# A change to a kernel

A Trainium2 kernel in Tile for eight cores. Each change is traced through the code before it is run; then its result is given, and at the end why.

## The inputs

From the reference program:

~~~python
D_MODEL = 1024
BATCH = 1
SEQ = 512
DEPTH = 2
CHUNK = 64
EPS = 1e-6
N_EVEN = (DEPTH + 1) // 2
N_ODD = DEPTH // 2
A_WIDTH = 512
A_BLOCKS = 8
A_BLOCK = A_WIDTH // A_BLOCKS
CONV_WIDTH = 4
RG_C = 8.0
B_HEADS = 8
B_HEAD_DIM = 64
B_WIDTH = B_HEADS * B_HEAD_DIM
LEFT_CHUNKS = 8
BAND = LEFT_CHUNKS + 1
REL_CLIP = 256
AB_IN = 2 * A_WIDTH + 3 * B_WIDTH
AB_MIX = A_WIDTH + B_WIDTH
C_HEADS = 8
C_DK = 128
C_DV = 128
C_WIDTH = C_HEADS * C_DK
C_IN = 2 * C_HEADS * C_DK + 2 * C_HEADS * C_DV
N_GROUPS = 4
EXPERTS_PER_GROUP = 8
N_EXPERTS = N_GROUPS * EXPERTS_PER_GROUP
TOP_K = 2
D_EXPERT = 512
MOE_BLOCK = 128
kernel_name = "hybrid_rglru_chunkattn_hgrn2_hmoe"
_drawn_inputs = setup_float32
def setup_float32(seed: int = 0) -> dict:
    key = jax.random.key(0)
    ks = jax.random.split(key, 24)
    def nrm(k, shape, scale):
        return jax.random.normal(k, shape, jnp.float32) * scale
    u = jax.random.uniform(ks[11], (N_EVEN, A_WIDTH), jnp.float32, minval=0.9, maxval=0.999)
    log_a = jnp.log(u) / RG_C
    rg_lambda = log_a - jnp.log(-jnp.expm1(log_a))
    return {
        "x": nrm(ks[0], (BATCH, SEQ, D_MODEL), 1.0),
        "norm_mix_g": 1.0 + nrm(ks[1], (DEPTH, D_MODEL), 0.02),
        "norm_ffn_g": 1.0 + nrm(ks[2], (DEPTH, D_MODEL), 0.02),
        "norm_final_g": 1.0 + nrm(ks[3], (D_MODEL,), 0.02),
        "ab_w_in": nrm(ks[4], (N_EVEN, D_MODEL, AB_IN), D_MODEL ** -0.5),
        "ab_conv_w": nrm(ks[5], (N_EVEN, CONV_WIDTH, A_WIDTH), CONV_WIDTH ** -0.5),
        "ab_conv_b": nrm(ks[6], (N_EVEN, A_WIDTH), 0.01),
        "rg_w_a": nrm(ks[7], (N_EVEN, A_BLOCKS, A_BLOCK, A_BLOCK), A_BLOCK ** -0.5),
        "rg_b_a": nrm(ks[8], (N_EVEN, A_WIDTH), 0.01),
        "rg_w_x": nrm(ks[9], (N_EVEN, A_BLOCKS, A_BLOCK, A_BLOCK), A_BLOCK ** -0.5),
        "rg_b_x": nrm(ks[10], (N_EVEN, A_WIDTH), 0.01),
        "rg_lambda": rg_lambda,
        "attn_rel_bias": nrm(ks[12], (N_EVEN, B_HEADS, 2 * REL_CLIP + 1), 0.1),
        "ab_w_out": nrm(ks[13], (N_EVEN, AB_MIX, D_MODEL), AB_MIX ** -0.5),
        "c_w_in": nrm(ks[14], (N_ODD, D_MODEL, C_IN), D_MODEL ** -0.5),
        "c_lb_logits": nrm(ks[15], (N_ODD + 1, C_WIDTH), 0.5),
        "c_norm_g": 1.0 + nrm(ks[16], (N_ODD, C_HEADS * C_DV), 0.02),
        "c_w_out": nrm(ks[17], (N_ODD, C_HEADS * C_DV, D_MODEL), (C_HEADS * C_DV) ** -0.5),
        "moe_router_group": nrm(ks[18], (DEPTH, D_MODEL, N_GROUPS), D_MODEL ** -0.5),
        "moe_router_expert": nrm(ks[19], (DEPTH, D_MODEL, N_EXPERTS), D_MODEL ** -0.5),
        "moe_w_gate": nrm(ks[20], (DEPTH, N_EXPERTS, D_MODEL, D_EXPERT), D_MODEL ** -0.5),
        "moe_w_up": nrm(ks[21], (DEPTH, N_EXPERTS, D_MODEL, D_EXPERT), D_MODEL ** -0.5),
        "moe_w_down": nrm(ks[22], (DEPTH, N_EXPERTS, D_EXPERT, D_MODEL), D_EXPERT ** -0.5),
    }
def setup_float32(seed=0):
    import zlib
    import numpy as np
    out = dict(_drawn_inputs(seed))
    spreads = {}
    factors = {'norm_final_g': 8.991, 'rg_b_a': 22.563, 'rg_b_x': 5.039, 'c_norm_g': 3.296}
    for name, (base, spread) in spreads.items():
        noise = np.random.default_rng([zlib.crc32(name.encode()), seed]).standard_normal(out[name].shape)
        drawn = base * np.exp(spread * noise) if base else spread * noise
        out[name] = __import__('jax').numpy.asarray(drawn.astype(out[name].dtype))
    for name, factor in factors.items():
        out[name] = (out[name] * factor).astype(out[name].dtype)
    return out
def setup_inputs():
    return {k: jnp.asarray(v).astype(jnp.bfloat16) for k, v in setup_float32(0).items()}
~~~

## The kernel

This version passes the check below. Parts that the changes do not touch are left out, as marked.

~~~python
import contextlib
import ml_dtypes
import numpy as np
import concourse.bass as bass
from concourse import mybir
from concourse.kernels.custom_comms import mesh
BF = mybir.dt.bfloat16
F32 = mybir.dt.float32
FR = mybir.dt.float32r
U8 = mybir.dt.uint8
I32 = mybir.dt.int32
ACT = mybir.ActivationFunctionType
OP = mybir.AluOpType
AX = mybir.AxisListType
G = [list(range(8))]
C8 = ("core_a", "core_b", "hbm")
CAP = 64
EPS = 1e-6
OVERFLOW = True
PACE = (2, 4, 3, 0)
def input_shard_spec():
    return {
# ... lines 23 to 29 left out
        "attn_rel_bias": (None, C8, None),
        "ab_w_out": (None, None, C8),
        "c_lb_logits": (None, C8),
        "c_norm_g": (None, C8),
        "c_w_out": (None, None, C8),
        "moe_router_group": (None, C8, None),
        "moe_router_expert": (None, C8, None),
        "moe_w_gate": (None, C8, None, None),
        "moe_w_up": (None, C8, None, None),
        "moe_w_down": (None, C8, None, None),
    }
def const_table():
    p = np.arange(128)[:, None]
    f = np.arange(128)[None, :]
    ident = (p == f)
    anti = (p + f == 127)
    tri = (p < f)
    iota = np.broadcast_to(np.arange(1, CAP + 1)[None, :], (128, CAP))
    causal = (p <= f)
    tokpt = np.broadcast_to(np.stack([np.tile(p + 1, (1, 4)), np.broadcast_to(np.arange(4)[None, :], (128, 4))], axis=2).reshape(128, 8), (128, 8))
    return np.ascontiguousarray(np.concatenate([ident, anti, tri, causal, iota, tokpt], axis=1).astype(ml_dtypes.bfloat16))
def kernel(tc, ins, outs):
    with contextlib.ExitStack() as es:
        Kernel(tc, ins, outs, es).run()
class Kernel:
    def __init__(self, tc, ins, outs, es):
        self.tc, self.nc, self.ins, self.out = tc, tc.nc, ins, outs[0]
        self.cp = es.enter_context(tc.sbuf_pool(name="cp", bufs=1))
        self.wp = es.enter_context(tc.sbuf_pool(name="wp", bufs=4))
        self.ps = es.enter_context(tc.psum_pool(name="ps", bufs=8))
    def bank(self, shape, dt=F32):
        return self.ps.tile(shape, dt, name="bank", tag="bank")
    @contextlib.contextmanager
    def exchange(self, *outs):
        with self.tc.collective(replica_groups=G, shared_outs=list(outs), sems=len(outs)) as cc:
            sems = list(cc.sems)
            def send(dst, src, **pattern):
                sem = sems.pop(0)
                inc = cc.remote_dma_broadcast_einops(dst, src, remote_sem=sem, **(pattern or {"repeat": "R p f -> S p R f"}))
                cc.wait_inc(sem, inc, acquire=[dst])
            yield send
    def table(self, name):
        return self.nc.scalar.preload_act_table_set(name)
    def after(self, inst, gate):
        info = mybir.DependencyInfo(mybir.DependencyClass.Sync, mybir.DependencyReason.DATA)
        self.tc.add_manual_dep(inst.ins, gate.ins.name, info, reason="pace")
    def run(self):
        with self.tc.manual_schedule(engines={mybir.EngineType.Activation}):
            self.body()
    def body(self):
        with self.stage("m0"):
            self.load_early()
            self.prep()
            mix = self.mixer0()
        with self.stage("e0"):
            h = self.moe(0, mix)
        with self.stage("m1"):
            mix = self.mixer1(h)
        with self.stage("e1"):
            self.moe(1, mix)
    @contextlib.contextmanager
    def stage(self, name):
        with self.tc.sbuf_pool(name=name, bufs=1, reuse_waits="tile") as self.sp:
            yield
    def load_early(self):
        nc, ins, cp, sp = self.nc, self.ins, self.cp, self.sp
        self.wif = sp.tile([128, 8, 320], FR, name="wif", tag="wif")
        self.xn = [sp.tile([128, 1024], BF, name="xn%d" % t, tag="x%d" % t) for t in range(4)]
        xv = ins["x"][0].rearrange("(t p) d -> p t d", p=128)
        tab = const_table()
        self.cb = cp.tile([128, tab.shape[1]], BF, name="cb")
# ... lines 101 to 103 left out
        self.rowsA = sp.tile([32, 128], BF, name="rowsA")
# ... lines 105 to 107 left out
        ext = sp.tile([1, 640], BF, name="ext")
# ... lines 109 to 112 left out
        self.wi = sp.tile([128, 8, 320], BF, name="wi", tag="wi")
# ... lines 114 to 122 left out
        self.wgb = sp.tile([64, 2, 64], BF, name="wgb")
# ... lines 124 to 126 left out
        extd = nc.dram_tensor("extd", [1, 640], BF)
        g.dma_start(out=extd[:, :], in_=ext[:])
        self.toep = sp.tile([128, 512], BF, name="toep")
        src = extd[0:1, 0:512]
        g.dma_start(out=self.toep[:], in_=bass.AP(src.tensor, src.offset, [[1, 128], [1, 512]]))
        self.rowsB = cp.tile([64, 128], BF, name="rowsB")
# ... lines 133 to 137 left out
        self.wr = cp.tile([128, 2, 36], BF, name="wr")
# ... lines 139 to 143 left out
        self.wo = [cp.tile([128, 8, 128], BF, name="wo%d" % l) for l in range(2)]
        self.wc = cp.tile([128, 8, 512], BF, name="wc")
        self.gfin = cp.tile([128, 128], BF, name="gfin")
# ... lines 147 to 155 left out
    def piece(self, dst, src):
        self.pieces.append((dst, src))
    def expert_pieces(self, l, es=(0, 1, 2, 3)):
        ins, wp = self.ins, self.wp
        for e in es:
            wg = wp.tile([128, 8, 512], BF, name="wg")
            wu = wp.tile([128, 8, 512], BF, name="wu")
            wd = wp.tile([128, 4, 1024], BF, name="wd")
            for w, name in ((wg, "moe_w_gate"), (wu, "moe_w_up"), (wd, "moe_w_down")):
                v = ins[name][l, e].rearrange("(k p) f -> p k f", p=128)
                n = v.shape[1] // 2
                for h in range(2):
                    self.piece(w[:, h * n:(h + 1) * n, :], v[:, h * n:(h + 1) * n, :])
            self.wexp.append((wg, wu, wd))
    def fetch(self, n, gate=None):
        for _ in range(min(n, len(self.pieces))):
            dst, src = self.pieces.pop(0)
            d = self.nc.sync.dma_start(out=dst, in_=src)
            if gate is not None:
                self.after(d, gate)
    def prep(self):
        nc, cp, sp = self.nc, self.cp, self.sp
        cb = self.cb
        self.table("natural_log_exp_and_others")
        self.idb, self.anti, self.tri, self.iota = cb[:, 0:128], cb[:, 128:256], cb[:, 256:384], cb[:, 512:512 + CAP]
        self.hGh = [cp.tile([128, 8, 256], BF, name="hGh%d" % h) for h in range(2)]
        self.mixG = cp.tile([128, 2, 8, 256], BF, name="mixG")
        self.lgG = [cp.tile([128, 8, 74], F32, name="lgG%d" % h) for h in range(2)]
        self.onesb = cp.tile([128, 128], BF, name="onesb")
        nc.vector.memset(self.onesb[:], 1.0)
        self.tokpt = cb[:, 512 + CAP:520 + CAP].rearrange("p (t a) -> p t a", a=2)
        self.iotok = cp.tile([128, 512], F32, name="iotok")
        nc.gpsimd.memset(self.iotok[:], 1.0)
        nc.vector.tensor_tensor_scan(self.iotok[:], self.iotok[:], self.iotok[:], 0.0, OP.mult, OP.add)
        self.eps = cp.tile([128, 1], F32, name="eps")
        nc.vector.memset(self.eps[:], EPS)
        self.idf = cp.tile([128, 128], F32, name="idf")
        nc.gpsimd.tensor_copy(self.idf[:], self.idb)
        self.causal_i = cp.tile([128, 128], I32, name="ci")
        nc.gpsimd.tensor_copy(self.causal_i[:], cb[:, 384:512])
        self.va = sp.tile([128, 32], F32, name="va")
    def prep_gates(self):
        nc, sp, va = self.nc, self.sp, self.va
        t = sp.tile([64, 8], F32, name="lamt")
# ... lines 200 to 216 left out
        self.c8 = sp.tile([64, 2], F32, name="c8")
        v.tensor_scalar(self.c8[:, 0:1], t[:, 6:7], 4.0, None, OP.mult)
        v.tensor_scalar(self.c8[:, 1:2], t[:, 6:7], -4.0, None, OP.mult)
        self.hb = sp.tile([128, 1], F32, name="hb")
        v.tensor_scalar(self.hb[:], va[:, 14:15], 0.5, None, OP.mult)
        self.dconv = sp.tile([64, 4, 2, 64], FR, name="dconv")
        for j in range(4):
            v.tensor_scalar(self.dconv[:, j], self.idf[0:64, 0:64].unsqueeze(1).to_broadcast([64, 2, 64]), va[0:64, 8 + j:9 + j], None, OP.mult)
        self.wgr = sp.tile([64, 128], FR, name="wgr")
        v.tensor_copy(self.wgr[:], self.wgb[:].rearrange("p a b -> p (a b)"))
    def prep_late(self):
# ... lines 228 to 230 left out
        vec = cp.tile([128, 64], F32, name="vec")
        self.vec = vec
        nc.vector.tensor_copy(vec[:], pv[:])
        self.wrf = cp.tile([128, 2, 36], F32, name="wrf")
        for l in range(2):
            nc.vector.tensor_scalar(self.wrf[:, l, :], self.wr[:, l, :], vec[:, bass.ds(self.vpid + 8 * l, 1)], None, OP.mult)
        lt = cp.tile([128, 8], F32, name="lbt")
# ... lines 238 to 246 left out
        self.gmix = cp.tile([128, 1], F32, name="gmix")
        nc.vector.tensor_copy(self.gmix[:], vec[:, bass.ds(self.vpid + 16, 1)])
    def rstd_of(self, ss, n, name):
        nc = self.nc
        o = self.cp.tile([128, n], F32, name="rstd_" + name)
        nc.scalar.activation(o[:], ss, ACT.Ln, scale=1.0 / 1024, bias=self.eps[:])
        nc.scalar.activation(o[:], o[:], ACT.Exp, scale=-0.5)
        return o
    def warm(self, n, gate=None):
        pw = self.bank([128, 480])
        for _ in range(n):
            i = self.nc.tensor.matmul(pw[:], lhsT=self.idb, rhs=self.cb[:, 0:480], start=True, stop=True)
            if gate is not None:
                info = mybir.DependencyInfo(mybir.DependencyClass.NoSync, mybir.DependencyReason.DATA)
                self.tc.add_manual_dep(i.ins, gate.ins.name, info, reason="order")
    def bcast_rows(self, rstd):
        nc, sp = self.nc, self.sp
        hl = sp.tile([128, 2, 4], BF, name="rhl")
# ... lines 265 to 271 left out
        rb = sp.tile([128, 512], F32, name="rb")
        nc.scalar.copy(rb[:], pb[:])
        return rb
    def mixer0(self):
        nc, sp, va = self.nc, self.sp, self.va
        ss = sp.tile([128, 4], F32, name="ss0")
        junk = sp.tile([128, 1024], BF, name="junk", tag="junk")
        xT = sp.tile([128, 8, 512], FR, name="xT")
        for t in range(4):
            nc.scalar.activation(junk[:], self.xn[t][:], ACT.Square, accum_out=ss[:, t:t + 1])
            for h in range(2):
# ... lines 283 to 286 left out
                o = xT[:, h * 4:h * 4 + 4, t * 128:(t + 1) * 128]
                if h and t:
                    nc.scalar.copy(o, pt[:])
                else:
                    nc.vector.tensor_copy(o, pt[:])
        self.warm(15)
# ... lines 293 to 310 left out
        xa = sp.tile([64, 515], FR, name="xa", tag="xa")
# ... lines 312 to 314 left out
        ga = sp.tile([64, 512], F32, name="ga", tag="ga")
        nc.vector.tensor_tensor(ga[:], zA[64:128, :], rb[64:128, :], OP.mult)
        gel = sp.tile([64, 512], F32, name="gel")
# ... lines 318 to 323 left out
        qT = sp.tile([64, 512], FR, name="qT", tag="x0")
        kT = sp.tile([64, 512], FR, name="kT", tag="x1")
        nc.vector.scalar_tensor_tensor(qT[:], zB[0:64, :], 0.125, rb[0:64, :], OP.mult, OP.mult)
        nc.vector.tensor_tensor(kT[:], zB[64:128, :], rb[64:128, :], OP.mult)
        xc = sp.tile([128, 512], FR, name="xc", tag="x2")
# ... lines 329 to 332 left out
        th = sp.tile([128, 512], F32, name="th", tag="x3")
        nc.scalar.activation(th[:], pr[:], ACT.Tanh, scale=0.5, bias=self.hb[:])
        tt = sp.tile([64, 512], F32, name="ttanh", tag="ttanh")
        nc.scalar.activation(tt[:], th[0:64, :], ACT.Tanh, scale=self.c8[:, 1:2], bias=self.c8[:, 1:2])
        self.table("natural_log_exp_and_others")
        td = sp.tile([128, 128], BF, name="td")
# ... lines 339 to 341 left out
        vT = sp.tile([64, 512], BF, name="vT", tag="junk")
# ... lines 343 to 346 left out
        v = sp.tile([128, 4, 64], BF, name="v")
        nc.vector.tensor_copy(v[:], pvt[:])
        pSs = []
        for t in range(4):
            L = (t + 1) * 128
            pS = self.bank([128, 512])
            nc.tensor.matmul(pS[:, 0:L], lhsT=qT[:, t * 128:L], rhs=kT[:, 0:L], start=True, stop=False, skip_group_check=True)
            for k in range(t + 1):
                tp = td[:] if k == t else self.toep[:, (t - k) * 128:(t - k + 1) * 128]
                nc.tensor.matmul(pS[:, k * 128:(k + 1) * 128], lhsT=tp, rhs=self.anti, start=False, stop=k == t, skip_group_check=True)
            pSs.append(pS)
        a = sp.tile([64, 512], F32, name="a")
        l1 = sp.tile([64, 512], F32, name="l1", tag="wif")
        l2 = sp.tile([64, 512], F32, name="l2", tag="junk")
        ix = sp.tile([64, 512], F32, name="ix", tag="xa")
        hs = sp.tile([64, 512], F32, name="hs", tag="ga")
        mix = [self.cp.tile([128, 256], BF, name="mix%d" % h) for h in range(2)]
        P = sp.tile([128, 4, 512], BF, name="P", tag="wi")
        mx = sp.tile([128, 4, 4], F32, name="mx")
        py = self.bank([128, 512])
        for t in range(4):
            nc.vector.tensor_reduce(mx[:, t, 0:1], pSs[t][:, 0:(t + 1) * 128], AX.X, OP.max, negate=True)
        def exp_of(t):
            L = (t + 1) * 128
            nc.scalar.activation(P[:, t, 0:L], pSs[t][:, 0:L], ACT.Exp, bias=mx[:, t, 0:1], accum_out=mx[:, t, 1:2])
        def attend(t):
            L = (t + 1) * 128
            nc.vector.reciprocal(mx[:, t, 2:3], mx[:, t, 1:2])
            nc.vector.tensor_scalar(P[:, t, 0:L], P[:, t, 0:L], mx[:, t, 2:3], None, OP.mult)
            pT = self.bank([128, 4, 128], BF)
            for k in range(t + 1):
                nc.tensor.transpose(pT[:, k, :], P[:, t, k * 128:(k + 1) * 128], self.idb)
            PT = sp.tile([128, 4, 128], BF, name="PT", bufs=2)
            nc.vector.tensor_copy(PT[:, 0:t + 1, :], pT[:, 0:t + 1, :])
            for k in range(t + 1):
                self.last_mm = nc.tensor.matmul(py[64:128, t * 128:L], lhsT=v[:, k, :], rhs=PT[:, k, :], start=k == 0, stop=k == t)
# ... lines 383 to 395 left out
        for h in range(2):
            sl = slice(h * 256, h * 256 + 256)
            if h == 0:
                nc.vector.tensor_tensor_scan(hs[:, sl], a[:, sl], ix[:, sl], 0.0, OP.mult, OP.add)
            else:
                nc.vector.tensor_tensor_scan(hs[:, sl], a[:, sl], ix[:, sl], hs[:, 255:256], OP.mult, OP.add)
                attend(2)
# ... lines 403 to 406 left out
        xres = self.cp.tile([128, 512], F32, name="xres", tag="xres")
        nc.gpsimd.tensor_copy(xres[:].unsqueeze(1), xT[:].bitcast(F32)[:, bass.ds(nc.gpsimd.partition_id(), 1), :])
        return mix, xres
    def moe(self, l, arg):
        nc, tc, cp, sp = self.nc, self.tc, self.cp, self.sp
        last = l == 1
        mix, res = arg
        self.es2 = contextlib.ExitStack()
        hp = [self.bank([128, 256]) for _ in range(2)]
        hT = cp.tile([128, 512], F32, name="hT", tag="hT")
        mixG = [self.mixG[:, h] for h in range(2)]
        sq = cp.tile([128, 512], BF, name="sq")
        lgG, hGh, rstd = self.lgG, self.hGh, []
        lt = cp.tile([128, 4, 37], F32, name="lt")
        lgs = [cp.tile([128, 74], F32, name="lgs%d" % h) for h in range(2)]
        hb = [cp.tile([128, 2, 128], BF, name="hb%d" % h) for h in range(2)]
        hn = cp.tile([128, 512], F32, name="hn32", tag="xres") if last else None
        PEV = {mybir.EngineType.PE, mybir.EngineType.DVE}
        with self.exchange(*mixG) as send:
            for h in range(2):
                send(mixG[h], mix[h][:])
        self.warm(6, self.last_mm)
        with tc.manual_schedule(engines=PEV), self.exchange(lgG[0][:], lgG[1][:], hGh[0][:], hGh[1][:]) as send:
            for h in range(2):
                sl = slice(h * 256, h * 256 + 256)
                for r in range(8):
                    i = nc.tensor.matmul(hp[h][:], lhsT=self.wo[l][:, r, :], rhs=mixG[h][:, r, :], start=r == 0, stop=r == 7)
                    if h == 0 and r == 0:
                        self.fetch(2, i)
                nc.vector.tensor_tensor(hT[:, sl], hp[h][:], res[:, sl], OP.add)
                lg = self.bank([128, 2, 37])
                nc.scalar.activation(sq[:, sl], hT[:, sl], ACT.Square)
                for t in range(2):
                    s2 = slice(h * 256 + t * 128, h * 256 + t * 128 + 128)
                    nc.tensor.matmul(lg[:, t, 0:36], lhsT=hT[:, s2], rhs=self.wrf[:, l, :], start=True, stop=True)
                for t in range(2):
                    s2 = slice(h * 256 + t * 128, h * 256 + t * 128 + 128)
                    nc.tensor.matmul(lg[:, t, 36:37], lhsT=sq[:, s2], rhs=self.onesb[:, 0:1], start=True, stop=True)
                nc.vector.tensor_copy(lgs[h][:], lg[:].rearrange("p t c -> p (t c)"))
                send(lgG[h][:], lgs[h][:])
            pn = self.bank([128, 512])
            for t in range(4):
                s2 = slice(t * 128, t * 128 + 128)
                nc.tensor.transpose(pn[:, s2], hT[:, s2], self.idf[:])
            self.warm(14)
            for h in range(2):
                nc.vector.tensor_reduce(lt[:, 2 * h:2 * h + 2, :].rearrange("p t c -> p (t c)"), lgG[h][:].rearrange("p r c -> p c r"), AX.X, OP.add)
                rs = self.rstd_of(lt[:, 2 * h:2 * h + 2, 36], 2, "m%d" % h)
                rstd.append(rs)
                for t in range(2):
                    nc.scalar.activation(hb[h][:, t, :], pn[:, h * 256 + t * 128:h * 256 + t * 128 + 128], ACT.Copy, scale=rs[:, t:t + 1])
                send(hGh[h][:], hb[h][:].rearrange("p t d -> p (t d)"))
            if last:
                nc.scalar.copy(hn[:], pn[:])
        s4 = sp.tile([128, 4, 8], F32, name="s4")
# ... lines 462 to 464 left out
        g4 = sp.tile([128, 4, 4], F32, name="g4")
        nc.vector.tensor_tensor(g4[:], gl, col(0).to_broadcast([128, 4, 4]), OP.subtract)
        oh = sp.tile([128, 4, 4], F32, name="oh")
        nc.vector.tensor_scalar(oh[:], g4[:], 0.0, -1e30, OP.is_lt, OP.mult)
        el = sp.tile([128, 4, 32], F32, name="el")
# ... lines 470 to 473 left out
        o1 = sp.tile([128, 4, 32], F32, name="o1")
# ... lines 475 to 478 left out
        o2 = sp.tile([128, 4, 32], F32, name="o2")
        nc.vector.tensor_tensor(o2[:], el[:], col(3).to_broadcast([128, 4, 32]), OP.is_equal)
        mine = bass.ds(self.vpid * 4, 4)
        A = sp.tile([128, 4, 4], BF, name="A")
        nc.vector.tensor_tensor(A[:], o1[:, :, mine], o2[:, :, mine], OP.add)
        order = self.es2.enter_context(tc.manual_schedule(engines={mybir.EngineType.PE}))
        pp = self.bank([128, 4, 4])
        nc.tensor.matmul(pp[:], lhsT=self.tri, rhs=A[:], start=True, stop=False, skip_group_check=True)
        for j in range(1, 4):
            nc.tensor.matmul(pp[:, j:4, :], lhsT=self.onesb[:], rhs=A[:, 0:4 - j, :], start=False, stop=j == 3, skip_group_check=True)
        self.warm(3)
        pos = sp.tile([128, 4, 4], F32, name="pos")
        i = nc.vector.scalar_tensor_tensor(pos[:], pp[:], 1.0, A[:], OP.add, OP.mult)
        self.fetch(30 if last else 8, i)
        S = self.slots(pos, hGh)
        xg = self.dispatch(l, S, hGh)
        for h in range(2):
            nc.vector.tensor_tensor(g4[:, 2 * h:2 * h + 2, :], g4[:, 2 * h:2 * h + 2, :], rstd[h][:].unsqueeze(2).to_broadcast([128, 2, 4]), OP.mult)
        nc.scalar.activation(g4[:], g4[:], ACT.Exp)
        nc.vector.tensor_reduce(col(1), g4[:], AX.X, OP.add)
        nc.vector.tensor_tensor(col(4), col(3), col(2), OP.subtract)
        for h in range(2):
            nc.vector.tensor_tensor(s4[:, 2 * h:2 * h + 2, 4:5], s4[:, 2 * h:2 * h + 2, 4:5], rstd[h][:].unsqueeze(2), OP.mult)
        nc.scalar.activation(col(4), col(4), ACT.Exp)
        nc.vector.scalar_tensor_tensor(col(5), col(4), 1.0, col(1), OP.add, OP.mult)
        nc.vector.reciprocal(col(5), col(5))
        nc.vector.tensor_tensor(col(6), col(4), col(5), OP.mult)
        gt = sp.tile([128, 2, 4, 4], F32, name="gt")
        nc.vector.tensor_tensor(gt[:, 0], o1[:, :, mine], col(5).to_broadcast([128, 4, 4]), OP.mult)
        nc.vector.tensor_tensor(gt[:, 1], o2[:, :, mine], col(6).to_broadcast([128, 4, 4]), OP.mult)
        nc.vector.tensor_tensor(gt[:, 0], gt[:, 0], gt[:, 1], OP.add)
        ghl = sp.tile([128, 4, 10], BF, name="ghl")
        nc.gpsimd.tensor_copy(ghl[:, :, 8:10], self.tokpt[:])
        nc.vector.tensor_copy(ghl[:, :, 0:4], gt[:, 0])
        nc.vector.tensor_tensor(ghl[:, :, 4:8], gt[:, 0], ghl[:, :, 0:4], OP.subtract)
        Aall = sp.tile([128, 4, 32], BF, name="Aall")
        nc.vector.tensor_tensor(Aall[:], o1[:], o2[:], OP.add)
        pcnt = self.bank([128, 32])
        for t in range(4):
            nc.tensor.matmul(pcnt[:], lhsT=self.onesb[:], rhs=Aall[:, t, :], start=t == 0, stop=t == 3)
        cnt = sp.tile([128, 1], I32, name="cnt")
        nc.vector.tensor_reduce(cnt[:], pcnt[:], AX.X, OP.max)
        gs, ti = self.slot_gates(S, ghl)
        self.es2.close()
        self.table("silu_and_others")
        tiG = cp.tile([128, 8, 2], F32, name="tiG")
        PTG = sp.tile([128, 8, 1024], BF, name="PTG")
        YG = [sp.tile([128, 8, 128], BF, name="YG%d" % pr) for pr in range(2)]
        V = nc.vector
        with tc.manual_schedule(engines=PEV):
            with self.exchange(tiG[:], YG[0][:]) as send:
                send(tiG[:], ti[:])
                def spread(pr, r0, r1):
                    for r in range(r0, r1):
                        V.tensor_scalar(PTG[:, r, pr * 512:(pr + 1) * 512], self.iotok[:], tiG[:, r, pr:pr + 1], None, OP.is_equal)
                e = [self.gate_up(l, 0, xg, not last), self.gate_up(l, 1, xg, not last)]
                Y = self.down(e, 0, gs)
                send(YG[0][:], Y[:], rearrange="R P S F -> S P R F")
                if not last:
                    self.expert_pieces(1, (0, 1))
                spread(0, 0, 4)
                e = [self.gate_up(l, 2, xg, not last)]
                spread(0, 4, 8)
                spread(1, 0, 2)
                e.append(self.gate_up(l, 3, xg, not last))
                spread(1, 2, 4)
                Y = self.down(e, 1, gs)
                if not last:
                    self.expert_pieces(1, (2, 3))
        self.beyond(l, cnt, pos, ghl, hn if last else hT, last)
        with self.exchange(YG[1][:]) as send:
            send(YG[1][:], Y[:], rearrange="R P S F -> S P R F")
            spread(1, 4, 8)
        self.table("natural_log_exp_and_others")
        if not last:
            hTg = sp.tile([128, 512], F32, name="hTg")
            nc.vector.tensor_scalar(hTg[:], hT[:], self.gmix[:], None, OP.mult)
        if not last:
            po = [self.bank([128, 256]) for _ in range(2)]
            h2 = cp.tile([128, 512], F32, name="h2")
            h16 = cp.tile([128, 512], BF, name="h16")
            for s in range(2):
                for h in range(2):
                    sl = slice(h * 256, h * 256 + 256)
                    for r in range(8):
                        mm = nc.tensor.matmul(po[h][:], lhsT=YG[s][:, r, :], rhs=PTG[:, r, s * 512 + h * 256:s * 512 + h * 256 + 256],
                                         start=s == 0 and r == 0, stop=s == 1 and r == 7)
            for h in range(2):
                sl = slice(h * 256, h * 256 + 256)
                nc.vector.scalar_tensor_tensor(h16[:, sl], po[h][:], self.gmix[:], hTg[:, sl], OP.mult, OP.add)
                nc.vector.tensor_tensor(h2[:, sl], po[h][:], hT[:, sl], OP.add)
            return h2, h16
        po = [self.bank([128, 128]) for _ in range(4)]
        for s in range(2):
            for t in range(4):
                for r in range(8):
                    nc.tensor.matmul(po[t][:], lhsT=PTG[:, r, s * 512 + t * 128:s * 512 + (t + 1) * 128],
                                     rhs=YG[s][:, r, :], start=s == 0 and r == 0, stop=s == 1 and r == 7)
        h3 = sp.tile([128, 4, 128], F32, name="h3")
        pay = [sp.tile([128, 130], F32, name="pay%d" % h) for h in range(2)]
        for t in range(4):
            nc.vector.tensor_tensor(h3[:, t], po[t][:], hn[:, t * 128:t * 128 + 128], OP.add)
        sq3 = sq[:].rearrange("p (t d) -> p t d", t=4)
        ob = sp.tile([128, 4, 1024], BF, name="ob")
        ov = self.out[0].rearrange("(t p) d -> p t d", p=128)
        payG = [sp.tile([128, 8, 130], F32, name="payG%d" % h) for h in range(2)]
        with self.exchange(payG[0][:], payG[1][:]) as send:
            for h in range(2):
                t2 = slice(2 * h, 2 * h + 2)
                for t in range(2):
                    nc.scalar.activation(sq3[:, 2 * h + t], h3[:, 2 * h + t], ACT.Square, accum_out=pay[h][:, 128 + t:129 + t])
                nc.vector.tensor_tensor(pay[h][:, 0:128].bitcast(BF).rearrange("p (t d) -> p t d", t=2), h3[:, t2],
                                        self.gfin[:].unsqueeze(1).to_broadcast([128, 2, 128]), OP.mult)
                send(payG[h][:], pay[h][:])
        for h in range(2):
            st = sp.tile([128, 2], F32, name="st%d" % h)
            nc.vector.tensor_reduce(st[:], payG[h][:, :, 128:130].rearrange("p r t -> p t r"), AX.X, OP.add)
            rf = self.rstd_of(st[:], 2, "f%d" % h)
            for t in range(2):
                o = ob[:, 2 * h + t, :].rearrange("p (r d) -> p r d", r=8)
                i = payG[h][:, :, t * 64:(t + 1) * 64].bitcast(BF)
                if t:
                    nc.scalar.activation(o, i, ACT.Copy, scale=rf[:, t:t + 1])
                else:
                    nc.vector.tensor_scalar(o, i, rf[:, t:t + 1], None, OP.mult)
                nc.sync.dma_start(out=ov[:, 2 * h + t, :], in_=ob[:, 2 * h + t, :])
    def slots(self, pos, hG):
        nc = self.nc
        P = self.sp.tile([128, 4, 4, CAP], BF, name="Pd")
        for t in range(4):
            nc.vector.tensor_tensor(P[:, t], pos[:, t, :].unsqueeze(2).to_broadcast([128, 4, CAP]),
                                    self.iota.unsqueeze(1).to_broadcast([128, 4, CAP]), OP.is_equal)
        return P
    def dispatch(self, l, P, hGh):
        nc = self.nc
        xg = self.sp.tile([128, 8, 4 * CAP], BF, name="xg")
        for k in range(8):
            px = self.bank([128, 4 * CAP])
            for t in range(4):
                nc.tensor.matmul(px[:], lhsT=hGh[t // 2][:, k, (t % 2) * 128:(t % 2) * 128 + 128],
                                 rhs=P[:, t].rearrange("p e s -> p (e s)"), start=t == 0, stop=t == 3)
            g = self.vec[:, 8 * l + k:8 * l + k + 1]
            if k % 2 == 0:
                nc.scalar.activation(xg[:, k, :], px[:], ACT.Copy, scale=g)
            else:
                nc.vector.tensor_scalar(xg[:, k, :], px[:], g, None, OP.mult)
        return xg
    def slot_gates(self, P, ghl):
        nc = self.nc
        gs = self.sp.tile([128, 2, 10], F32, name="gs", bufs=2)
        gc = self.sp.tile([128, 2], F32, name="gc", bufs=2)
        ti = self.sp.tile([128, 2], F32, name="ti", bufs=2)
        pg = self.bank([128, 2, 10])
        w = 2 * CAP
        if w < 128:
            nc.vector.memset(ti[:], 0.0)
        for pr in range(2):
            for t in range(4):
                nc.tensor.matmul(pg[0:w, pr, :], lhsT=P[:, t, 2 * pr:2 * pr + 2].rearrange("p e s -> p (e s)"),
                                 rhs=ghl[:, t, :], start=t == 0, stop=t == 3)
        nc.vector.tensor_copy(gs[0:w].rearrange("p r c -> p (r c)"), pg[0:w].rearrange("p r c -> p (r c)"))
        nc.vector.scalar_tensor_tensor(ti[0:w], gs[0:w, :, 9], 128.0, gs[0:w, :, 8], OP.mult, OP.add)
        for pr in range(2):
            for j in range(2):
                sl = slice(CAP * j, CAP * j + CAP)
                e = 2 * pr + j
                nc.vector.tensor_tensor(gc[sl, pr:pr + 1], gs[sl, pr, e:e + 1], gs[sl, pr, 4 + e:5 + e], OP.add)
        return gc, ti
    def slots_T(self, P):
        nc = self.nc
        w = 2 * CAP
        PT = self.sp.tile([128, 2, 512], BF, name="PTm")
        if w < 128:
            nc.vector.memset(PT[:], 0.0)
        for s in range(2):
            pt = self.bank([128, 512], BF)
            for t in range(4):
                nc.tensor.transpose(pt[0:w, t * 128:(t + 1) * 128], P[:, t, 2 * s:2 * s + 2].rearrange("p e s -> p (e s)"), self.idb)
            i = nc.scalar.copy(PT[0:w, s, :], pt[0:w, :])
        return PT, i
    def gate_up(self, l, e, xg, pace=False):
        nc, sp = self.nc, self.sp
        wg, wu, wd = self.wexp[l * 4 + e]
        pg = self.bank([128, 2, 4, CAP])
        sg = sp.tile([128, 4 * CAP], F32, name="sg", bufs=2)
        he = sp.tile([128, 4, CAP], BF, name="he", bufs=4)
        for i, ww in ((0, wg), (1, wu)):
            for m in range(4):
                for k in range(8):
                    nc.tensor.matmul(pg[:, i, m, :], lhsT=ww[:, k, m * 128:(m + 1) * 128],
                                     rhs=xg[:, k, e * CAP:(e + 1) * CAP], start=k == 0, stop=k == 7)
        nc.scalar.activation(sg[:], pg[:, 0].rearrange("p m s -> p (m s)"), ACT.Silu)
        i = nc.vector.tensor_tensor(he[:].rearrange("p m s -> p (m s)"), pg[:, 1].rearrange("p m s -> p (m s)"), sg[:], OP.mult)
        if pace:
            self.fetch(PACE[e], i)
        return he, wd
    def down(self, hes, pr, gc, name="Y"):
        nc = self.nc
        w = 2 * CAP
        Y = self.sp.tile([128, 8, 128], BF, name=name, bufs=2)
        if w < 128:
            nc.vector.memset(Y[:], 0.0)
        pY = [self.bank([128, 512]) for _ in range(2)]
        for j, (he, wd) in enumerate(hes):
            for h in range(2):
                for m in range(4):
                    nc.tensor.matmul(pY[h][j * CAP:(j + 1) * CAP, :], lhsT=he[:, m, :], rhs=wd[:, m, h * 512:(h + 1) * 512],
                                     start=m == 0, stop=m == 3)
        for h in range(2):
            o = Y[0:w, 4 * h:4 * h + 4, :].rearrange("p s d -> p (s d)")
            if h:
                nc.scalar.activation(o, pY[h][0:w, :], ACT.Copy, scale=gc[0:w, pr:pr + 1])
            else:
                nc.vector.tensor_scalar(o, pY[h][0:w, :], gc[0:w, pr:pr + 1], None, OP.mult)
        return Y
    def beyond(self, l, cnt, pos, ghl, res, last):
        nc, tc = self.nc, self.tc
        if OVERFLOW:
            load = nc.values_load(cnt[0:1, 0:1], min_val=0, max_val=512)
            with tc.If(load > CAP):
                self.overflow(l, pos, ghl, res, last)
    def overflow(self, l, pos, ghl, res, last):
        nc, tc, sp, ins = self.nc, self.tc, self.sp, self.ins
        hGh, acc = self.hGh, self.mixG
        nc.vector.memset(acc[:], 0.0)
        with tc.For_i(0, 512 // CAP - 1):
            nc.vector.tensor_scalar(pos[:], pos[:], float(-CAP), None, OP.add)
            P = self.slots(pos, hGh)
            xg = self.dispatch(l, P, hGh)
            gc, _ = self.slot_gates(P, ghl)
            PT, _ = self.slots_T(P)
            Ys = [self.down([self.gate_up(l, 2 * pr + j, xg) for j in range(2)], pr, gc, "Yo") for pr in range(2)]
            for d in range(8):
                po = self.bank([128, 512])
                for pr in range(2):
                    nc.tensor.matmul(po[:], lhsT=Ys[pr][:, d, :], rhs=PT[:, pr, :], start=pr == 0, stop=pr == 1)
                nc.vector.tensor_tensor(acc[:, :, d, :], acc[:, :, d, :], po[:].rearrange("p (h t) -> p h t", h=2), OP.add)
        with self.exchange(hGh[0][:], hGh[1][:]) as send:
            for h in range(2):
                send(hGh[h][:], acc[:, h], rearrange="R P S F -> S P R F")
        ex = self.bank([128, 512])
        for h in range(2):
            if last:
                for t in range(2):
                    o = ex[:, h * 256 + t * 128:h * 256 + t * 128 + 128]
                    for r in range(8):
                        nc.tensor.matmul(o, lhsT=hGh[h][:, r, t * 128:(t + 1) * 128], rhs=self.idb, start=r == 0, stop=r == 7)
            else:
                for r in range(8):
                    nc.tensor.matmul(ex[:, h * 256:h * 256 + 256], lhsT=self.idb, rhs=hGh[h][:, r, :], start=r == 0, stop=r == 7)
        nc.vector.tensor_tensor(res[:], res[:], ex[:], OP.add)
    def mixer1(self, arg):
        nc, sp, vec = self.nc, self.sp, self.vec
        hT, h16 = arg
        hGh = self.hGh
        sq = sp.tile([128, 512], BF, name="sq1")
        s1 = sp.tile([128, 4], F32, name="s1")
        sG = self.cp.tile([128, 8, 4], F32, name="sG")
        pss = self.bank([128, 4])
        with self.exchange(hGh[0][:], hGh[1][:], sG[:]) as send:
            for h in range(2):
                sl = slice(h * 256, h * 256 + 256)
                send(hGh[h][:], h16[:, sl])
                nc.scalar.activation(sq[:, sl], hT[:, sl], ACT.Square)
                for t in (2 * h, 2 * h + 1):
                    nc.tensor.matmul(pss[:, t:t + 1], lhsT=sq[:, t * 128:(t + 1) * 128], rhs=self.onesb[:, 0:1], start=True, stop=True)
            nc.vector.tensor_copy(s1[:], pss[:])
            send(sG[:], s1[:])
        wc = self.wc
        z = {n: [self.bank([128, 256]) for h in range(2)] for n in "fq"}
        def project_z(n, j, h):
            for k in range(8):
                i = nc.tensor.matmul(z[n][h][:], lhsT=wc[:, k, j * 128:(j + 1) * 128], rhs=hGh[h][:, k, :], start=k == 0, stop=k == 7)
            return i
        HALF = [slice(0, 256), slice(256, 512)]
        st = sp.tile([128, 4], F32, name="st1")
        i = nc.vector.tensor_reduce(st[:], sG[:].rearrange("p r t -> p t r"), AX.X, OP.add)
        self.fetch(15, i)
        rstd = self.rstd_of(st[:], 4, "c")
        project_z("f", 1, 0)
        project_z("f", 1, 1)
        rb = self.bcast_rows(rstd)
# ... lines 761 to 769 left out
        T = lambda n, dt=F32, shape=(128, 512): sp.tile(list(shape), dt, name=n)
        V, A, P = nc.vector, nc.scalar, nc.gpsimd
# ... lines 772 to 787 left out
        with self.tc.manual_schedule(engines={mybir.EngineType.DVE}):
            for h, sl in enumerate(HALF):
                V.tensor_tensor(zf[:, sl], z["f"][h][:], rb[:, sl], OP.mult)
                V.tensor_scalar(zf[:, sl], zf[:, sl], -80.0, None, OP.max)
# ... lines 792 to 794 left out
                P.tensor_tensor(zf[:, sl], zf[:, sl], l1[:, sl], OP.add)
            for h, sl in enumerate(HALF):
                V.tensor_tensor(zq[:, sl], z["q"][h][:], rb[:, sl], OP.mult)
                V.tensor_scalar(uq[:, sl], zq[:, sl], -1.0, 80.0, OP.mult, OP.min)
            for sl in HALF:
                A.activation(uq[:, sl], uq[:, sl], ACT.Exp)
                A.activation(uq[:, sl], uq[:, sl], ACT.Ln, bias=1.0)
            for h, sl in enumerate(HALF):
                ts = slice(2 * h, 2 * h + 2)
                mid = b[:, ts, :, 15]
                V.tensor_tensor(lf[:, sl], l2[:, sl], l1[:, sl], OP.subtract)
# ... lines 806 to 821 left out
                if h == 0:
                    for h2, s2 in enumerate(HALF):
                        V.tensor_tensor(zg[:, s2], z["g"][h2][:], rb[:, s2], OP.mult)
                        P.tensor_scalar(sg[:, s2], zg[:, s2], -1.0, 80.0, OP.mult, OP.min)
            for h, sl in enumerate(HALF):
                ts = slice(2 * h, 2 * h + 2)
                two = range(2 * h, 2 * h + 2)
                for t in two:
# ... lines 830 to 847 left out
                for r in range(4):
                    rs = slice(32 * r, 32 * r + 32)
                    if r < 3:
                        A.copy(Af[rs, ts, 32 * r + 32:128], pa[rs, ts, 32 * r + 32:128])
# ... lines 852 to 866 left out
            mix = [self.cp.tile([128, 256], BF, name="mix%d" % h) for h in range(2)]
            for h in range(2):
                po = self.bank([128, 256])
                for t2 in range(2):
                    t = 2 * h + t2
                    o = po[:, t2 * 128:(t2 + 1) * 128]
                    if t:
                        nc.tensor.matmul(o, lhsT=Vb[:, t - 1, :], rhs=qs[:, t].rearrange("p c s -> p (c s)"), start=True, stop=False)
                    nc.tensor.matmul(o, lhsT=v[:, t, :], rhs=Af[:, t, :], start=t == 0, stop=True)
                osq = sp.tile([128, 256], BF, name="osq%d" % h)
                A.activation(osq[:], po[:], ACT.Square)
                pq = self.bank([128, 256])
                self.last_mm = nc.tensor.matmul(pq[:], lhsT=self.onesb[:], rhs=osq[:], start=True, stop=True)
                rl = sp.tile([128, 256], F32, name="rl%d" % h)
                A.activation(rl[:], pq[:], ACT.Ln, scale=1.0 / 128, bias=self.eps[:])
                A.activation(rl[:], rl[:], ACT.Exp, scale=-0.5)
                osb = sp.tile([128, 256], F32, name="osb%d" % h)
                V.scalar_tensor_tensor(osb[:], po[:], vec[:, 24:25], sg[:, h * 256:(h + 1) * 256], OP.mult, OP.mult)
                V.tensor_tensor(mix[h][:], osb[:], rl[:], OP.mult)
        return mix, hT
~~~

## The check

Each version is built for the chip and then run in the instruction-level simulator with its race detector on. The run must end, and the outputs must be finite and agree with the reference within bounds. A version can fail by a data race, a semaphore race, a deadlock, NaN or inf, wrong values, a read of memory that it has not written, or a refusal by the build. The simulator fills memory that was never written with NaN and refuses most reads of bytes that still belong to an earlier tile. Tile gives a tile its slot at its first write; tiles of one tag take their slots in the order in which the code first writes them, while other ready work may be reordered; a deadlock over slots is found when the kernel is built. The race detector takes semaphore waits and drains, with what follows from them, as order. Queue order serves between TensorE's matmuls and transposes, except in the row-tile case below; on another engine it does not order a compute instruction's write after an earlier compute instruction's read, whatever the distance. It also counts as data races, when nothing orders them, two engines on one PSUM bank and 32-partition quadrant, reads included; two matmuls from different row tiles of one tiling mode into one bank and quadrant; and two Pool instructions in which different Q7 cores both read or both write the same 16 partitions, the cores being counted from each operand's start partition. A wait on an engine's compute instruction covers its earlier compute instructions. Most reads of SBUF or PSUM bytes last written under another tensor's name are refused, padding included.

## Change 1, to the kernel above

~~~diff
--- before.py
+++ after.py
@@ -525,55 +525,51 @@
         PTG = sp.tile([128, 8, 1024], BF, name="PTG")
         YG = [sp.tile([128, 8, 128], BF, name="YG%d" % pr) for pr in range(2)]
         V = nc.vector
+        po = [self.bank([128, 128]) for _ in range(4)] if last else [self.bank([128, 256]) for _ in range(2)]
+        def combine(s):
+            for t in range(4 if last else 2):
+                n = 128 if last else 256
+                for r in range(8):
+                    y, p = YG[s][:, r, :], PTG[:, r, s * 512 + t * n:s * 512 + (t + 1) * n]
+                    nc.tensor.matmul(po[t][:], lhsT=p if last else y, rhs=y if last else p, start=s == 0 and r == 0, stop=s == 1 and r == 7)
         with tc.manual_schedule(engines=PEV):
             with self.exchange(tiG[:], YG[0][:]) as send:
                 send(tiG[:], ti[:])
                 def spread(pr, r0, r1):
                     for r in range(r0, r1):
                         V.tensor_scalar(PTG[:, r, pr * 512:(pr + 1) * 512], self.iotok[:], tiG[:, r, pr:pr + 1], None, OP.is_equal)
-                e = [self.gate_up(l, 0, xg, not last), self.gate_up(l, 1, xg, not last)]
-                Y = self.down(e, 0, gs)
+                e = [self.gate_up(l, 0, xg, not last)]
+                spread(0, 0, 4)
+                e.append(self.gate_up(l, 1, xg, not last))
+                spread(0, 4, 8)
+                if not last:
+                    hTg = sp.tile([128, 512], F32, name="hTg")
+                    V.tensor_scalar(hTg[:], hT[:], self.gmix[:], None, OP.mult)
+                e.append(self.gate_up(l, 2, xg, not last))
+                Y = self.down(e[:2], 0, gs)
                 send(YG[0][:], Y[:], rearrange="R P S F -> S P R F")
                 if not last:
                     self.expert_pieces(1, (0, 1))
-                spread(0, 0, 4)
-                e = [self.gate_up(l, 2, xg, not last)]
-                spread(0, 4, 8)
-                spread(1, 0, 2)
+                spread(1, 0, 4)
                 e.append(self.gate_up(l, 3, xg, not last))
-                spread(1, 2, 4)
-                Y = self.down(e, 1, gs)
+                spread(1, 4, 8)
+                Y = self.down(e[2:], 1, gs)
                 if not last:
                     self.expert_pieces(1, (2, 3))
+            combine(0)
         self.beyond(l, cnt, pos, ghl, hn if last else hT, last)
         with self.exchange(YG[1][:]) as send:
             send(YG[1][:], Y[:], rearrange="R P S F -> S P R F")
-            spread(1, 4, 8)
         self.table("natural_log_exp_and_others")
+        combine(1)
         if not last:
-            hTg = sp.tile([128, 512], F32, name="hTg")
-            nc.vector.tensor_scalar(hTg[:], hT[:], self.gmix[:], None, OP.mult)
-        if not last:
-            po = [self.bank([128, 256]) for _ in range(2)]
             h2 = cp.tile([128, 512], F32, name="h2")
             h16 = cp.tile([128, 512], BF, name="h16")
-            for s in range(2):
-                for h in range(2):
-                    sl = slice(h * 256, h * 256 + 256)
-                    for r in range(8):
-                        mm = nc.tensor.matmul(po[h][:], lhsT=YG[s][:, r, :], rhs=PTG[:, r, s * 512 + h * 256:s * 512 + h * 256 + 256],
-                                         start=s == 0 and r == 0, stop=s == 1 and r == 7)
             for h in range(2):
                 sl = slice(h * 256, h * 256 + 256)
                 nc.vector.scalar_tensor_tensor(h16[:, sl], po[h][:], self.gmix[:], hTg[:, sl], OP.mult, OP.add)
                 nc.vector.tensor_tensor(h2[:, sl], po[h][:], hT[:, sl], OP.add)
             return h2, h16
-        po = [self.bank([128, 128]) for _ in range(4)]
-        for s in range(2):
-            for t in range(4):
-                for r in range(8):
-                    nc.tensor.matmul(po[t][:], lhsT=PTG[:, r, s * 512 + t * 128:s * 512 + (t + 1) * 128],
-                                     rhs=YG[s][:, r, :], start=s == 0 and r == 0, stop=s == 1 and r == 7)
         h3 = sp.tile([128, 4, 128], F32, name="h3")
         pay = [sp.tile([128, 130], F32, name="pay%d" % h) for h in range(2)]
         for t in range(4):
@@ -679,9 +675,9 @@
         if w < 128:
             nc.vector.memset(Y[:], 0.0)
         pY = [self.bank([128, 512]) for _ in range(2)]
-        for j, (he, wd) in enumerate(hes):
-            for h in range(2):
-                for m in range(4):
+        for h in range(2):
+            for m in range(4):
+                for j, (he, wd) in enumerate(hes):
                     nc.tensor.matmul(pY[h][j * CAP:(j + 1) * CAP, :], lhsT=he[:, m, :], rhs=wd[:, m, h * 512:(h + 1) * 512],
                                      start=m == 0, stop=m == 3)
         for h in range(2):
@@ -695,7 +691,7 @@
         nc, tc = self.nc, self.tc
         if OVERFLOW:
             load = nc.values_load(cnt[0:1, 0:1], min_val=0, max_val=512)
-            with tc.If(load > CAP):
+            with tc.If(load > CAP, preferred_fallthrough_block=False):
                 self.overflow(l, pos, ghl, res, last)
     def overflow(self, l, pos, ghl, res, last):
         nc, tc, sp, ins = self.nc, self.tc, self.sp, self.ins
~~~

### Trace

1. The diff, hunk by hunk.
   - Hunk 1a: `po` is made before the expert phase (4 tiles `[128,128]` F32 if `last`, else 2 of `[128,256]`), tag `bank`. `combine(s)` holds the final matmuls.
   - Hunk 1b: the DVE and PE orders change: `spread(0,..)` comes between gate_ups, `hTg` moves up, gate_up 2 precedes the first `down`, and all of `spread(1,..)` comes before the second exchange. List `e` grows to four.
   - Hunk 1c: `combine(0)` goes before `beyond`, `combine(1)` after the second exchange.
   - Hunk 2: `down` nests h, m, j instead of j, h, m, on banks `pY[0]` and `pY[1]`.
   - Hunk 3: `tc.If` gets `preferred_fallthrough_block=False`.

2. Slots of tag `bank`, 8 of them. The slot comes at the first write, so `po` occupies nothing until `combine(0)`. First writes in code order are now pg0, pg1, pg2, pY0, pY1, pg3, pY0', pY1', po0 and on. A pg is 2*4*64*4 = 2048 bytes, one bank. pg0 is freed by `he` of expert 0 on DVE, which depends only on gate_up 0 and its Silu. At `combine(0)` with `last`, live tiles are at most the 2 pY' and the 4 po, six of 8. Inside `overflow`, 4 po stay live and 4 slots remain. The widest need is one pg or px followed by two pY, each released by its evacuation. The slots suffice even where the If is built but not taken.

3. Cross-engine order in the manual section.
   - PE: g0, g1, g2, down0, g3, down1, combine(0).
   - DVE: he0, spread(0,0,4), he1, spread(0,4,8), hTg (layer 0), he2, evacuation of pY[0], spread(1,0,4), he3, spread(1,4,8), evacuation, as written.
   - ACT is manual over the whole body: Silu 0, 1, 2, the copy of pY[1], Silu 3, the copy.
   
   Can a wait close a ring? he2 needs g2 and Silu 2, and g2 needs only weights and `xg`. down0 needs he0 and he1, which precede its evacuation on DVE. `sg` has 2 buffers, and Silu 2 needs the buffer that he0 frees. `he` has `bufs=4`, and all four experts fit at once. `e[:2]` is (0,1) and `e[2:]` is (2,3). Every edge points backward in these lists, so there is no ring.

4. Does DVE now wait for peers in a place that blocks the peers? `spread(0,0,4)` reads `tiG` before this core sends `YG[0]`. `tiG` is filled by `send(tiG[:], ti[:])`, the first line of the block, with `ti` from `slot_gates` before it. Each core's `tiG` send needs none of its spreads. The `YG[0]` send needs `Y`, hence local spreads, hence only the peers' `tiG`. Two levels, no cycle. `wait_inc(sem, inc, acquire=[dst])` was traced with each send, and each output has its own semaphore, so reading `tiG` here stands behind its own wait.

5. `combine(0)` reads `YG[0]` after the exchange block closes and PTG columns 0 to 511, written by spread(0,0,4) and spread(0,4,8). First trip, t=0, r=0: start=True on po[0]. Middle, r=4: start=False. Last of s=0, r=7: start and stop False. `combine(1)` reads columns 512 to 1023: for `last`, t=3 gives 896:1024; for layer 0, t=1 gives 768:1024. Its only stop is at r=7. Operands: `last` has lhsT PTG `[128,128]` and rhs YG `[128,128]`; layer 0 has lhsT YG and rhs PTG `[128,256]`. Both match the removed code.

6. Is the open group harmed across the If? The Trainium skill's page on PSUM says a start clears bits only in its own 2 KiB bank and the quadrants written. Each po is a live tile with its own bank, and `overflow` uses other slots. `stop` has no effect on the hardware bits. The partial sums survive, and no other engine reads them before `combine(1)`.

7. `down` interleaves j. For h=0, m=0: j=0 writes partitions 0-63 with start, then j=1 writes 64-127 with start. m=1 adds to both, and m=3 stops both. Does the second start clear the first group's bits? The zero region is bank times written quadrants (same page): j=0 owns quadrants 0 and 1, j=1 owns 2 and 3. They are disjoint, so both sums stand. Race: lhsT `he[:, m, :]` covers all 128 rows, so the two are column tiles of one full row tile, and column tiles may share a bank on disjoint partitions. Both groups finish before the evacuation of `pY[h]`.

8. Weights. `gate_up` 2 now calls `fetch(3)` before `expert_pieces(1, (0, 1))` fills the queue. Could a needed piece be missed? Call R the pieces left after expert 1. With R at least 3, the same three leave. With R below 3, the old code also took up to three layer-1 pieces and the new one takes only R; every older piece still leaves. The layer-1 pieces then have 15 + 2 + 30 = 47 pops before layer 1's gate_up 0, against 24 pieces plus leftovers that sit ahead of them in the queue. Those leftovers are popped no later than before, as the queue is first in, first out. The initial queue lies in left-out lines of load_early, but the comparison does not need it. down0 now comes after expert 2's fetch, which cannot withhold wd 0 or 1.

9. `hTg` moves above `beyond`. Who writes `hT` afterwards? In layer 0, `res` is `hT` and `overflow` ends with `nc.vector.tensor_tensor(res[:], res[:], ex[:], OP.add)`. So if the If is taken, `hTg` lacks `ex`, and `h16` (sent to mixer1) lacks the overflow contribution while `h2` has it. That is a real fault, conditional on load above 64.

10. Is the branch taken in layer 0? `cnt` is the largest of 32 expert counts. 512 tokens times 2 choices over 32 experts gives 32 on average. Router columns have 1024 random entries and equal norm to a few per cent. Tokens are independent normals plus a mixer term, whose time-correlated share (slow recurrence times the mean of gelu) is small beside x. Binomial spread is about 5.5, group size included. A count of 65 lies near six such deviations, fewer with correlation. The scaled inputs (`rg_b_a`, `rg_b_x`) do not touch the router weights. Not proven, but the branch is most likely not taken in layer 0. Layer 1 does not use `hTg`.

11. Remaining accesses. `hTg` is `sp`, one name, `bufs=1`, so the pool total does not grow. It reads `hT` and `gmix`, both written earlier, and its later WAR with the overflow add is tracked by tile. The second exchange now holds only the send, and `YG[1]` is still read after it. `V.tensor_scalar` on SBUF operands is legal. The `preferred_fallthrough_block` keyword concerns block placement by its name; the Trainium skill does not say more, and no printed line shows it refused.

12. Weighing. Banks, waits, groups and fetch counts all close. The riskiest new access is the early read of `hT` into `hTg`, harmless where `load > CAP` is false in layer 0, which step 10 finds likely. The forecast is a pass, with wrong values as the runner-up should layer 0 overflow.

Verdict before the run: it passes the check (chance of passing: 81 in 100).

### Result

The version deadlocked.

~~~text
concourse.bass_interp.DeadlockException: Deadlock detected!
Tile bank_1177 (needed by I-1156, BassTileConditionalBlock from kernel.py::694) is waiting for a slot of tag 'bank' (without tag= or offset=, a tile's tag is its name) of pool 'ps' (bufs=8); only 2 of that tag's slots are held (by bank_761, bank_762), but this control-flow block can't start until as many are free as its body uses.
If the tiles on a line above must be live at the same time, raise bufs= for their tag or give some of them another tag.
Core 0, ins I-1630, InstRemoteDMABroadcastHostgenTriggerAnt from kernel.py::64 deadlocked waiting for instruction I-1609, InstRemoteWaitInc from kernel.py::69 to start in instruction I-1630
Core 0, ins I-1630, InstRemoteDMABroadcastHostgenTriggerAnt from kernel.py::64 deadlocked waiting for instruction I-1606, InstRemoteDMABroadcastHostgenTriggerAnt from kernel.py::64 to start in instruction I-1630
Core 0, ins I-1630, InstRemoteDMABroadcastHostgenTriggerAnt from kernel.py::64 deadlocked waiting for instruction I-1611, InstRemoteWaitInc from kernel.py::69 to start in instruction I-1630
Core 0, ins I-1631, InstRegisterAlu from kernel.py::64 deadlocked waiting for instruction I-1607, InstRegisterAlu from kernel.py::64 to start in instruction I-1631
Core 0, ins I-1631, InstRegisterAlu from kernel.py::64 deadlocked waiting for instruction I-1608, InstRemoteDMABroadcastHostgenTriggerAnt from kernel.py::68 to start in instruction I-1631
Core 0, ins I-1632, InstRemoteDMABroadcastHostgenTriggerAnt from kernel.py::68 deadlocked waiting for instruction I-1630, InstRemoteDMABroadcastHostgenTriggerAnt from kernel.py::64 to complete in instruction I-1632
Core 0, ins I-1632, InstRemoteDMABroadcastHostgenTriggerAnt from kernel.py::68 deadlocked waiting for instruction I-1631, InstRegisterAlu from kernel.py::64 to start in instruction I-1632
[cut]
~~~

## Trying a fix

The message puts bank_1177 under the conditional block of line 694, the `tc.If` of `beyond`. It needs as many free slots as its body uses; bank_761 and bank_762 hold two of eight. These are layer 0's `po`, first written by `combine(0)` and read only after `combine(1)`, behind the block. `dispatch` alone makes eight banks, so six are likely too few. Layer 1 would hold four. The entries for lines 64, 68 and 69 lie in `exchange`, likely consequences; the tail is cut. `combine(0)` ahead of `beyond` set this off. No bank may cross the If. Eight banks fill PSUM, so a new tag has no room. Adding the first partial into `hT` or `hn` frees the banks without new storage. `hTg`, step 9's fault, must then follow the If.

~~~diff
--- before.py
+++ after.py
@@ -526,11 +526,12 @@
         YG = [sp.tile([128, 8, 128], BF, name="YG%d" % pr) for pr in range(2)]
         V = nc.vector
-        po = [self.bank([128, 128]) for _ in range(4)] if last else [self.bank([128, 256]) for _ in range(2)]
         def combine(s):
+            po = [self.bank([128, 128]) for _ in range(4)] if last else [self.bank([128, 256]) for _ in range(2)]
             for t in range(4 if last else 2):
                 n = 128 if last else 256
                 for r in range(8):
                     y, p = YG[s][:, r, :], PTG[:, r, s * 512 + t * n:s * 512 + (t + 1) * n]
-                    nc.tensor.matmul(po[t][:], lhsT=p if last else y, rhs=y if last else p, start=s == 0 and r == 0, stop=s == 1 and r == 7)
+                    nc.tensor.matmul(po[t][:], lhsT=p if last else y, rhs=y if last else p, start=r == 0, stop=r == 7)
+            return po
         with tc.manual_schedule(engines=PEV):
             with self.exchange(tiG[:], YG[0][:]) as send:
@@ -543,7 +544,4 @@
                 e.append(self.gate_up(l, 1, xg, not last))
                 spread(0, 4, 8)
-                if not last:
-                    hTg = sp.tile([128, 512], F32, name="hTg")
-                    V.tensor_scalar(hTg[:], hT[:], self.gmix[:], None, OP.mult)
                 e.append(self.gate_up(l, 2, xg, not last))
                 Y = self.down(e[:2], 0, gs)
@@ -557,11 +555,17 @@
                 if not last:
                     self.expert_pieces(1, (2, 3))
-            combine(0)
+            base = hn if last else hT
+            part = combine(0)
+            n = 512 // len(part)
+            for t in range(len(part)):
+                V.tensor_tensor(base[:, t * n:(t + 1) * n], part[t][:], base[:, t * n:(t + 1) * n], OP.add)
         self.beyond(l, cnt, pos, ghl, hn if last else hT, last)
         with self.exchange(YG[1][:]) as send:
             send(YG[1][:], Y[:], rearrange="R P S F -> S P R F")
         self.table("natural_log_exp_and_others")
-        combine(1)
+        po = combine(1)
         if not last:
+            hTg = sp.tile([128, 512], F32, name="hTg")
+            nc.vector.tensor_scalar(hTg[:], hT[:], self.gmix[:], None, OP.mult)
             h2 = cp.tile([128, 512], F32, name="h2")
             h16 = cp.tile([128, 512], BF, name="h16")
~~~

Each `combine` now has its own groups, and the Vector adds release the first set before the If, so its body can have all eight slots in both layers. At most six are live before it. `hT` or `hn` carries the first partial and any overflow sum, and `hTg` is taken after both. No SBUF tile is added. The float32 sum merely changes its order. The remaining risk is an untested part that the deadlock hid: the early spreads, the interleaved `down`, or the If keyword. Chance of passing: 87 in 100.

The patched version passed the check.

The run confirms that the deadlock is gone, though the patched version was not run on a chip. The patch cures the fault and keeps `combine(0)` before the If. It gives up the single accumulation over both halves and the early `hTg`, and adds Vector additions. "No bank may cross the If" says more than was shown: the message shows that six free slots are too few, but it does not give the number that the body uses, and a bank may stay open across a block where enough slots stay free for its body. That the overflow arm ran is not shown, so its sums are untested.

## Why change 1 failed

The deciding rule comes from the message: a control-flow block cannot start until as many slots of a tag are free as its body uses. Tiles that are open before the block, are not used in it and are released only behind it therefore close a ring with it when they leave fewer slots free than that. In the kernel before the change, `po` was first written after the If. A tile gets its slot at its first write, so `po` held none there.

On a chip. The build stops while the instructions are being ordered, so no program exists and nothing reaches a chip.

The trace in hindsight. Step 2 went wrong: "Inside `overflow`, 4 po stay live and 4 slots remain." It counted how many banks are live together, as if the body could take slots one at a time while others were held. It never asked how many slots the conditional block must find free before it starts. Step 12 repeats the error with "Banks, waits, groups and fetch counts all close."

Step 6 reasoned soundly about the bits and the separate banks, but its "`overflow` uses other slots" rests on step 2's error: the block could not start on the slots that were left.

Step 9's fault is real in the code. The patched version mends it by computing `hTg` after `beyond`, where it takes in both the first partial and any overflow sum. Whether the branch was taken in layer 0 is not shown, so the pass does not test that mend. Step 8's counts of 47 pops and 24 pieces hold.

To carry over. When a change first writes a tile before a control-flow block such as `tc.If` that does not use it, and releases it only after, as with a PSUM accumulation held open here, check that as many slots of its tag are still free as the block's body uses, because the block waits for them together before it starts, even where a smaller number is live at once.
